# A change to a kernel

A Trainium2 kernel in raw Bass. Each change is traced through the code before it is run; then its result is given, and at the end why.

## The inputs

From the reference program:

~~~python
D_MODEL = 1024
BATCH = 1
SEQ = 128
DEPTH = 2
DEC_BATCH = 1
DEC_SEQ = 1024
PAST_LEN = 128
GRID_W = 64
EPS = 1e-6
N_BRANCH = 3
FN_WIDTH = D_MODEL // 4
FN_GROUPS = 4
POOL_WINDOWS = (2, 4, 8, 16)
POOL_WIDTH = D_MODEL // 4
POOL_GC = POOL_WIDTH // len(POOL_WINDOWS)
N_HEADS = 8
QK_NOPE = D_MODEL // 16
QK_ROPE = D_MODEL // 32
V_DIM = D_MODEL // 16
Q_RANK = D_MODEL // 4
KV_RANK = D_MODEL // 8
ATT_WIDTH = N_HEADS * V_DIM
ROPE_THETA = 10000.0
Q_BLOCK = 128
IN_SIZES = (FN_WIDTH, FN_WIDTH, POOL_WIDTH, POOL_WIDTH, Q_RANK, KV_RANK, QK_ROPE, ATT_WIDTH, N_BRANCH * D_MODEL)
IN_WIDTH = sum(IN_SIZES)
kernel_name = "hybrid_fourier_pool_mla_diffusion_step"
_drawn_inputs = setup_inputs
def setup_inputs(seed: int = 0) -> dict:
    key = jax.random.key(seed)
    ks = jax.random.split(key, 24)
    f32 = jnp.float32
    def nrm(k, shape, s):
        return jax.random.normal(k, shape, f32) * s
    return {
        'x_prompt': nrm(ks[0], (BATCH, SEQ, D_MODEL), 1.0),
        'x_sample': nrm(ks[1], (DEC_BATCH, DEC_SEQ, D_MODEL), 1.0),
        'cache_ckv': nrm(ks[2], (DEC_BATCH, DEPTH, PAST_LEN, KV_RANK), 1.0),
        'cache_krope': nrm(ks[3], (DEC_BATCH, DEPTH, PAST_LEN, QK_ROPE), 1.0),
        'c': nrm(ks[4], (DEC_BATCH, D_MODEL), 1.0),
        'c_ctx': nrm(ks[5], (D_MODEL,), 1.0),
        'norm_g': 1.0 + nrm(ks[6], (DEPTH, D_MODEL), 0.02),
        'w_mod': nrm(ks[7], (DEPTH, D_MODEL, 3 * D_MODEL), 0.5 * D_MODEL ** -0.5),
        'b_mod': nrm(ks[8], (DEPTH, 3 * D_MODEL), 0.01),
        'w_in': nrm(ks[9], (DEPTH, D_MODEL, IN_WIDTH), D_MODEL ** -0.5),
        'pool_w': nrm(ks[10], (DEPTH, len(POOL_WINDOWS), POOL_GC, POOL_GC), POOL_GC ** -0.5),
        'pool_scale': 1.0 + nrm(ks[11], (DEPTH, POOL_WIDTH), 0.02),
        'q_norm_g': 1.0 + nrm(ks[12], (DEPTH, Q_RANK), 0.02),
        'w_q_up': nrm(ks[13], (DEPTH, Q_RANK, N_HEADS * (QK_NOPE + QK_ROPE)), Q_RANK ** -0.5),
        'kv_norm_g': 1.0 + nrm(ks[14], (DEPTH, KV_RANK), 0.02),
        'w_kv_up': nrm(ks[15], (DEPTH, KV_RANK, N_HEADS * (QK_NOPE + V_DIM)), KV_RANK ** -0.5),
        'w_br_a': nrm(ks[16], (DEPTH, FN_WIDTH, D_MODEL), FN_WIDTH ** -0.5),
        'w_br_b': nrm(ks[17], (DEPTH, POOL_WIDTH, D_MODEL), POOL_WIDTH ** -0.5),
        'w_br_c': nrm(ks[18], (DEPTH, ATT_WIDTH, D_MODEL), ATT_WIDTH ** -0.5),
        'w_out': nrm(ks[19], (DEPTH, D_MODEL, D_MODEL), D_MODEL ** -0.5),
        'final_norm_g': 1.0 + nrm(ks[20], (D_MODEL,), 0.02),
    }
def setup_inputs(seed=0):
    import zlib
    import numpy as np
    out = dict(_drawn_inputs(seed))
    spreads = {}
    factors = {'cache_ckv': 8.0,
     'cache_krope': 8.0,
     'norm_g': 2.944,
     'b_mod': 3.979,
     'pool_scale': 8.0,
     'q_norm_g': 8.0,
     'w_q_up': 2.746,
     'kv_norm_g': 2.918,
     'final_norm_g': 2.947}
    for name, (base, spread) in spreads.items():
        noise = np.random.default_rng([zlib.crc32(name.encode()), seed]).standard_normal(out[name].shape)
        drawn = base * np.exp(spread * noise) if base else spread * noise
        out[name] = __import__('jax').numpy.asarray(drawn.astype(out[name].dtype))
    for name, factor in factors.items():
        out[name] = (out[name] * factor).astype(out[name].dtype)
    return out
~~~

## The kernel

This version passes the check below. Parts that the changes do not touch are left out, as marked.

~~~python
import numpy as np
from concourse import mybir
from concourse.alu_op_type import AluOpType as ALU
F32 = mybir.dt.float32
F32R = mybir.dt.float32r
ACT = mybir.ActivationFunctionType
AX = mybir.AxisListType
P = 128
D = 1024
DEPTH = 2
SEQ = 128
LAT = 1024
PAST = 128
TOK = LAT + SEQ
TT = TOK // P
KF = D // P
CH = 384
NCH = TOK // CH
CT = CH // P
HEADS = 8
NOPE, ROPE, VDIM = 64, 32, 64
QR, KVR = 256, 128
KEYS = LAT + PAST + SEQ
KS = KEYS // P
EPS = 1e-6
GRID_W = 64
WINDOWS = (2, 4, 8, 16)
COL_AIN, COL_AZ, COL_BIN, COL_BZ, COL_Q, COL_KV, COL_CZ, COL_G = 0, 256, 512, 768, 1024, 1280, 1440, 1952
LATENT = QR + KVR + 32
TOK_UNITS = tuple((COL_AIN + P * i, P) for i in range(2)) + tuple((COL_Q + P * i, min(P, LATENT - P * i)) for i in range(4))
FEAT_COLS = tuple(COL_BIN + P * i for i in range(2)) + tuple(COL_AZ + P * i for i in range(2)) \
    + tuple(COL_BZ + P * i for i in range(2)) + tuple(COL_CZ + P * i for i in range(4))
PAD = 8
SAMPLE0, PROMPT0, POOLW = PAD, PAD + LAT + 2 * PAD, LAT + SEQ + 4 * PAD
KVW = 224
def make_tables():
    n = np.arange(P)
    def cs(r, length, scale):
        ang = 2 * np.pi * ((n[:, None] * (8 * n[None, :] + r)) % length) / length if length == LAT \
            else 2 * np.pi * ((n[:, None] * n[None, :]) % length) / length
        return np.cos(ang) * scale, np.sin(ang) * scale
# ... lines 42 to 69 left out
    sign = np.tile(np.r_[-np.ones(8), np.ones(8)], 2)
# ... lines 71 to 86 left out
def bank_plan():
    phases = []
    def add(layer, name, first, banks, count):
        phases.append(((layer, name), first, banks, count))
# ... lines 91 to 94 left out
    for l in range(DEPTH):
# ... lines 96 to 101 left out
        add(l, "chan", 0, 6, 6)
        add(l, "attn", 6, 2, len(attention_items()))
        add(l, "score", 0, 5, HEADS * (3 * TT - 2))
        add(l, "mixed", 5, 1, HEADS * GROUPS)
        add(l, "gate", 0, 3, 3 * 3 * KF)
# ... lines 107 to 122 left out
GATE_ROWS = 17
BRANCH_TILES = ((0, 2), (2, 4), (4, 8))
LATER = [(0, m) for m in range(16, 24)] + [(l, m) for l in range(1, DEPTH) for m in range(24)]
OUT_COLS = ((0, 256), (256, 640), (640, 1024))
OUT_TILES = ((4, 6), (0, 3), (3, 6))
OUT_DEST = (0, 1, 2, 3, 4, 5, 0, 1)
NORM_IN_OUT = {5: (0, 0, 3), 6: (0, 3, 6), 7: (0, 6, 8)}
NORM_IN_ROWS = {1: 1, 4: 2}
def later(u):
    units = 3 * KF - 2
    return range(len(LATER) * min(u, units) // units, len(LATER) * min(u + 1, units) // units)
def later_item(n):
    n0 = later(GATE_ROWS)[0]
    return ("later", n) if n < n0 else ("last", n - n0)
TILES = HEADS * TT
GROUPS = 5
K_CHUNKS = ((0, 512), (512, 768), (768, 1280))
K_PLACES = (0, 512, 0)
def parts(m):
    return 1 if m % TT == 8 else 3
def score_item(m, c):
    h, j = divmod(m, TT)
    return h * (3 * TT - 2) + 3 * j + c
STEPS = TILES + 3
PE_STEP = (("turn", 0), ("score", 0), ("mix", 0), ("turn", 1), ("score", 1), ("mix", 1),
           ("turn", 2), ("score", 2), ("mix", 2))
DVE_STEP = (("beside", 0), ("unmix", 0), ("low", 0), ("sum", 0), ("max", 0), ("low", 1),
            ("max", 1), ("low", 2))
GATE_STEPS = (TILES - TT + 2, TILES - TT + 4)
BESIDE_STEPS = (1, 2, 3, 4, 5, 6)
def mix_slots(s):
    slots = [None, None, None]
    h, j = divmod(s, TT)
    if j in (3, 5, 7) and h < HEADS:
        slots[1], slots[2] = (h, (j - 3) // 2, (0, 1)), (h, (j - 3) // 2, (2, 3, 4))
    if j in (4, 6, 8) and h < HEADS:
        slots = [(h, (j - 4) // 2, (5,)), (h, (j - 4) // 2, (6, 7)), (h, (j - 4) // 2, (8,))]
    if h and j == 0:
        slots[1], slots[2] = (h - 1, 3, (0, 1)), (h - 1, 3, (2, 3, 4))
    if h and j == 1:
        slots = [(h - 1, 3, (5,)), (h - 1, 3, (6, 7)), (h - 1, 3, (8,))]
    if h and j == 2:
        slots[1] = (h - 1, 4, (0,))
    return slots
VALUE_PARTS = ((0, 9), (9, 10))
def new_values(s):
    h, j = divmod(s, TT)
    return (h // 2, j - 1) if h % 2 == 0 and 0 < h < HEADS and j in (1, 2) else None
def turned(m, c):
    if not 0 <= m < TILES:
        return None
    if parts(m) == 3:
        return c
    return 0 if c == 2 else None
def mixed_in(s):
    for slot in mix_slots(s):
        if slot and (slot[2][-1] == 8 or slot[1] == 4):
            return slot[:2]
    return None
def beside(s):
    h, j = divmod(s, TT)
    if j in BESIDE_STEPS and h + 1 < HEADS:
        n = BESIDE_STEPS.index(j)
        return [("qk"[n // 3], h + 1, n % 3)]
    return []
def attention_items():
    order = [(kind, 0, i) for kind in "kq" for i in range(3)]
    for s in range(STEPS):
        if 1 <= s <= TILES:
            order += [("t", s - 1, g) for g in range(parts(s - 1))]
        order += beside(s)
    return {key: n for n, key in enumerate(order)}
def hybrid_step(nc, x_prompt, x_sample, cache_ckv, cache_krope, c, c_ctx, norm_g, w_mod, b_mod, w_in,
                pool_w, pool_scale, q_norm_g, w_q_up, kv_norm_g, w_kv_up, w_br_a, w_br_b, w_br_c,
                w_out, final_norm_g, tab, y_prompt, y_sample, new_ckv, new_krope, park_hi, park_lo, rows_mid):
    plan = bank_plan()
    base = 16512
    class Region:
        def __init__(self, start, size):
            self.at, self.end = start, start + size
        def put(self, name, shape, dt=F32):
            t = nc.alloc_sbuf_tensor_at(name, [P] + shape, dt, offset=self.at)
            self.at += (4 * int(np.prod(shape)) + 31) // 32 * 32
            assert self.at <= self.end, name
            return t
# ... lines 208 to 213 left out
    def region(name):
        return Region(*starts[name])
# ... lines 216 to 227 left out
    XB = r.put("branch_high_ab", [2, TOK], F32R)
# ... lines 229 to 256 left out
    BR = region("br").put("branch", [KF, TOK])
    BS = region("br").put("branch_split", [KF, TOK], F32R)
# ... lines 259 to 266 left out
    XH = r.put("xn_high", [KF, TOK], F32R)
    XL = r.put("xn_low", [KF, TOK], F32R)
    r = region("xy")
    qhatT = r.put("qhatT", [2, TOK], F32R)
    V = r.put("values", [KS, HEADS * VDIM])
# ... lines 272 to 278 left out
    XR = r.put("spectrum", [2, 2, 6, P])
    H = region("r2").put("rows", [TT, D])
    Y = region("r2").put("merged", [KF, TOK])
# ... lines 282 to 288 left out
    PT = r.put("probsT", [2, 2, 9, 2 * P], F32R)
# ... lines 290 to 292 left out
    U = r.put("dft_u", [8, 256])
# ... lines 294 to 322 left out
    PS = nc.alloc_psum_tensor("ps", [P, 8, 512], F32)
    sems = {}
    def S(name):
        if name not in sems:
            sems[name] = nc.alloc_semaphore(name)
        return sems[name]
# ... lines 329 to 331 left out
    SMALL = 16 * 13
    attn = attention_items()
    def item(l, phase, n):
        first, banks, start = plan[(l, phase)]
        return first + n % banks, start[n % banks] + n // banks
    def pe_takes(pe, l, phase, n):
        b, use = item(l, phase, n)
        if use:
            pe.wait_ge(bank_free[b], use)
        return b
    def filled(eng, l, phase, n):
        b, use = item(l, phase, n)
        eng.wait_ge(bank_full[b], use + 1)
        return b
    def read_out(eng, l, phase, n):
        b, use = item(l, phase, n)
        eng.wait_ge(bank_free[b], use + 1)
    units = []
    unit_at = {}
    def unit(key, srcs, split, release):
        unit_at[key] = len(units)
        units.append((srcs, split, release))
# ... lines 354 to 357 left out
    def split_unit(key, srcs, dest, release):
        nonlocal n_split
        unit(key, srcs, n_split, None)
        split_plan.append((unit_at[key], dest, last_in.get(dest)))
        last_in[dest] = release
        n_split += 1
    def wcols(w, l, c0, width=P):
        return w[l].rearrange("(k p) n -> p k n", p=P)[:, :, c0:c0 + width]
# ... lines 366 to 393 left out
    def split_dest(d):
        if d >= 6:
            return wlat[:, :, :, P * (d - 6):min(P * (d - 5), LATENT)]
        return bs[:, 4 + d if d < 2 else d - 2]
    def head_columns(h):
        u, c0 = h % 2, h * (NOPE + ROPE)
        yield wq[:, u, :, 0:NOPE + ROPE], wq_low[:, u, :, 0:NOPE + ROPE], wq_raw[:, :, c0:c0 + NOPE + ROPE]
        for a2 in range(2):
            cols = slice(NOPE + ROPE + 16 * a2, NOPE + ROPE + 16 * a2 + 16)
            src = wq_raw[:, :, c0 + NOPE + 16 * a2:c0 + NOPE + 16 * a2 + 16]
            yield (wq[:, u, :, cols].rearrange("p k (f e) -> p k f e", e=8),
                   wq_low[:, u, :, cols].rearrange("p k (f e) -> p k f e", e=8),
                   src.rearrange("p k (f e) -> p k f e", e=8)[:, :, ::-1, :])
    def raw_unit(n):
        if n in in_place:
            return ws_raw[:, in_place[n], 1]
        return raw[:, n % 4, :, 0:units[n][0][0][2].shape[-1]]
    split_no = {u: k for k, (u, _, _) in enumerate(split_plan)}
    split_k = {key: split_no[n] for key, n in unit_at.items() if n in split_no}
    def turned_place(m, gg, part):
        h, j = divmod(m, TT)
        if j == 8:
            return PTp[:, part:part + 1, :]
        return PT[:, (j // 2) % 2, part, 3 * gg:3 * gg + 3, (j % 2) * P:(j % 2) * P + P]
    def pair_values(pair, k0, k1):
        return V[:, k0:k1, pair * P:(pair + 1) * P].rearrange("p k (h v) -> p k h v", h=2)
    def sums_place(m):
        j = m % TT
        return rinvTp[:] if j == 8 else rinvT[:, (j // 2) % 2, (j % 2) * P:(j % 2) * P + P]
    def arrived(eng, n):
        eng.wait_ge(raw_in[n % 4], arrived_at[n])
    def load_units(sp, lo, hi):
        for n in range(lo, hi):
            srcs = units[n][0]
            if n >= 4:
                _, k, release = units[n - 4]
                if k is not None:
                    sp.wait_ge(S("split_low"), k + 1)
                elif len(release) == 1:
                    sp.wait_ge(S("mod_sum"), release[0])
                else:
                    filled(sp, *release)
            for k0, k1, src in srcs:
                sp.dma_start(raw_unit(n)[:, k0:k1, :], src).then_inc(raw_in[n % 4], 16)
    def load_branch(sp, l, u):
        b3, j = divmod(u, KF)
        k0, k1 = BRANCH_TILES[b3]
        sp.dma_start(wbr[:, u % 2, 0:k1 - k0, :], wcols((w_br_a, w_br_b, w_br_c)[b3], l, j * P))\
            .then_inc(S(f"branch_in{u % 2}"), 16)
    def branch_high(k):
        return XB[:, k % 2, :] if k < 4 else BS[:, k - 4, :]
    def rows_arrived(eng, ch, times):
        eng.wait_ge(S(f"rows_in{ch}"), 16 * CT * times)
    def low_done(eng, n):
        eng.wait_ge(S("xn_low_even"), (n + 1) // 2)
        if n // 2:
            eng.wait_ge(S("xn_low_odd"), n // 2)
    Y_PIECES = [(ch, j) for ch in range(NCH) for j in range(KF - 1)] + [(ch, KF - 1) for ch in range(NCH)]
    def y_low_done(eng, l, ch):
        eng.wait_ge(S("y_low"), NCH * KF * l + (18, 22, 24)[ch])
    def cond_parts(c):
        return [(0, 0, CH)] if (c + 1) * CH <= LAT else [(0, 0, LAT - c * CH), (1, LAT - c * CH, CH)]
# ... lines 456 to 458 left out
    def _(sp):
# ... lines 460 to 467 left out
        def load_rows(t):
            sp.dma_start(H[:, t, :], xs[:, t, :] if t < 8 else x_prompt[0]).then_inc(S(f"rows_in{t // CT}"), 16)
# ... lines 470 to 481 left out
        for l in range(DEPTH):
# ... lines 483 to 498 left out
            if l:
                for dst, src in ((q_scale, "q_scale"), (pool_mat, "vec_zero")):
                    sp.dma_start(dst[:], tab[src]).then_inc(S("const_in"), 16)
            sp.wait_ge(S("const_in"), 48 + 32 * l)
            for g in range(4):
                o = 64 * (g % 2)
                sp.dma_start(pool_mat[o:o + 64, g // 2, o:o + 64], pool_w[l, g]).then_inc(S("small_in"), 16)
            load_units(sp, unit_at[("feat", l, 2)], unit_at[("feat", l, 9)] + 1)
            sp.wait_ge(S("lat_ready"), l + 1)
            sp.dma_start(new_ckv[0, l], kvk[:, 9, 0:KVR]).then_inc(S("stored"), 16)
            sp.dma_start(new_krope[0, l], kvk[:, 9, KVR:KVR + ROPE]).then_inc(S("stored"), 16)
            sp.wait_ge(S("parked"), 16 * 6 * (l + 1))
            filled(sp, l, "feat", 29)
            sp.dma_start(seq_dft[:], tab["seq_dft"]).then_inc(S("dft_in"), 16)
            sp.dma_start(chan_dft[:], tab["chan_dft"]).then_inc(S("dft_in"), 16)
            filled(sp, l, "attn", attn[("k", HEADS - 1, 2)])
            load_units(sp, unit_at[("gate", l, 0)], unit_at[("gate", l, 1)] + 1)
            for u in range(2):
                load_branch(sp, l, u)
            def back(full, parked, k0, k1, name, ch=None):
                sl = slice(0, TOK) if ch is None else slice(ch * CH, (ch + 1) * CH)
                sp.dma_start(full[:, k0:k1, sl].bitcast(F32), parked[:, k0:k1, sl]).then_inc(S(name), 16)
            filled(sp, l, "score", (HEADS - 1) * (3 * TT - 2) - 1)
            sp.wait_ge(S("v_ready"), HEADS * (l + 1))
            back(XH, park_hi, 0, KF, "xn_high_back")
            back(XL, park_lo, 3, 4, "xn_back")
            filled(sp, l, "score", HEADS * (3 * TT - 2) - 1)
            back(XL, park_lo, 0, 3, "xn_back")
            back(XL, park_lo, 4, 6, "xn_back")
            filled(sp, l, "attn", attn[("t", TILES - 2, 2)])
            for ch in range(NCH):
                back(XL, park_lo, 6, KF, f"xn_back{ch}", ch)
            at_unit = unit_at[("gate", l, 1)] + 1
            filled(sp, l, "mixed", HEADS * GROUPS - 1)
            for u in range(2, 3 * KF):
# ... lines 534 to 536 left out
                load_units(sp, at_unit, unit_at[("gate", l, u)] + 1)
                at_unit = max(at_unit, unit_at[("gate", l, u)] + 1)
            filled(sp, l, "branch", 3 * (3 * KF - 3) + 2)
            load_branch(sp, l, 3 * KF - 1)
# ... lines 541 to 564 left out
    def _(act):
        a = nc.scalar
        def split_high(key):
            k = split_k[key]
            n, dest, free_after = split_plan[k]
            arrived(act, n)
            if free_after:
                filled(act, *free_after)
            a.activation(split_dest(dest)[:, 0], raw_unit(n), ACT.Copy).then_inc(S("split_high"), 1)
        def squares(l, ch, out=xhat):
            if l and out is not xhat:
                act.wait_ge(S("rows_added"), 3 * TT * l)
            if l * NCH + ch:
                act.wait_ge(S("roots"), l * NCH + ch)
            for tt in range(CT):
                t = ch * CT + tt
                if tt and out is not xhat:
                    act.wait_ge(S("squares"), (l * NCH + ch) * CT + tt)
                if l == 0:
# ... lines 584 to 588 left out
        def roots(l, ch):
            act.wait_ge(S("mean_sq"), l * NCH + ch + 1)
            a.activation(root[:], ssq[:], ACT.Sqrt).then_inc(S("roots"), 1)
# ... lines 592 to 614 left out
        for l in range(DEPTH):
# ... lines 616 to 689 left out
            def exps(m, c):
                if c == 0:
                    act.wait_ge(S("negmax"), l * TILES + m + 1)
                    if m >= 2:
                        filled(act, l, "attn", attn[("t", m - 2, parts(m - 2) - 1)])
                n = score_item(m, c)
                b = filled(act, l, "score", n)
                w = CH if parts(m) == 3 else P
                a.activation((P0, P1)[m % 2][:, c * CH:c * CH + w], PS[:, b, 0:w], ACT.Exp,
                             bias=negmax[:, m % 2:m % 2 + 1], accum_out=partsum[:, m % 2, c:c + 1])\
                    .then_inc(bank_free[b], 1)
            def turned_high(m, gg):
                h, j = divmod(m, TT)
                b = filled(act, l, "attn", attn[("t", m, gg)])
                if m == 0 and gg == 0:
                    act.wait_ge(S("stored"), 32 * (l + 1))
                if gg == 0:
                    if j < 8 and h * 4 + j // 2 >= 2:
                        hh, gr = divmod(h * 4 + j // 2 - 2, 4)
                        filled(act, l, "mixed", hh * GROUPS + gr)
                    if j == 8 and h:
                        filled(act, l, "mixed", h * GROUPS - 1)
                n = parts(m)
                ins = a.activation(turned_place(m, gg, 0), PS[:, b, 0:n * P].rearrange("p (k c) -> p k c", k=n), ACT.Copy)
                if gg == n - 1:
                    if j < 8 and j % 2 == 0 and h * 4 + j // 2 >= 2:
                        hh, gr = divmod(h * 4 + j // 2 - 2, 4)
                        act.wait_ge(S("gated"), (l * HEADS + hh) * GROUPS + gr + 1)
                    if j == 8 and h:
# ... lines 719 to 721 left out
            def lift(hh, gr):
                G = hh * GROUPS + gr
                w = 2 * P if gr < 4 else P
                b = filled(act, l, "mixed", G)
                if l * HEADS * GROUPS + G:
                    act.wait_ge(S("gated"), l * HEADS * GROUPS + G)
                rows = slice(VDIM * (hh % 2), VDIM * (hh % 2) + VDIM)
                lows = slice(VDIM * (1 - hh % 2), VDIM * (1 - hh % 2) + VDIM)
                a.activation(mixed_out[rows, 0:w], PS[lows, b, 0:w], ACT.Copy).then_inc(S("lifted"), 1)
            def beside_high(kind, h, i):
                if kind == "q":
                    sl = slice(i * CH, (i + 1) * CH)
                    read_out(act, l, "attn", attn[(kind, h, i)])
                    if h >= 2 and i == 0:
                        filled(act, l, "score", (h - 1) * (3 * TT - 2) - 1)
                    a.activation(qT[:, h % 2, 0, sl], qtmp[:, i % 2, :], ACT.Copy).then_inc(S("q_high"), 1)
                elif kind == "k":
                    b = filled(act, l, "attn", attn[(kind, h, i)])
                    c0, c1 = K_CHUNKS[i]
                    o = K_PLACES[i]
                    act.wait_ge(S("q_low"), (l * HEADS + h) * 3 + (3 if h else 0))
                    if i == 2:
                        act.wait_ge(S("k_low"), (l * HEADS + h) * 3 + 1)
                    elif l * HEADS + h:
                        act.wait_ge(S("k_low"), (l * HEADS + h) * 3)
                    a.activation(ktmp[0:NOPE, o:o + c1 - c0], PS[0:NOPE, b, 0:c1 - c0], ACT.Copy).then_inc(bank_free[b], 1)
            def values_high(pair, part):
                k0, k1 = VALUE_PARTS[part]
                if pair:
                    filled(act, l, "mixed", 2 * pair * GROUPS - 2 + part)
                else:
                    for n in (KS - 2, KS - 1):
                        read_out(act, l, "val", n)
                    filled(act, l, "seq", 11)
                a.activation(vh[:, k0:k1, 0:4:3, :], pair_values(pair, k0, k1), ACT.Copy).then_inc(S("v_high"), 1)
            for i in range(3):
# ... lines 758 to 762 left out
            for s in range(STEPS):
                if s and mixed_in(s - 1):
                    lift(*mixed_in(s - 1))
                for c in range(3):
                    if turned(s - 1, c) is not None:
                        turned_high(s - 1, turned(s - 1, c))
                    if s < TILES and c < parts(s):
                        exps(s, c)
                    if c == 0 and s:
                        for it in beside(s - 1):
                            if it[0] == "q":
                                beside_high(*it)
                for it in beside(s):
                    if it[0] == "k":
                        beside_high(*it)
                if new_values(s):
                    values_high(*new_values(s))
# ... lines 780 to 782 left out
            def branch_tile_high(k):
                a.activation(branch_high(k), BR[:, k, :], ACT.Copy).then_inc(S("br_high"), 1)
            def branch_weights_high(u):
                k0, k1 = BRANCH_TILES[u // KF]
                act.wait_ge(S(f"branch_in{u % 2}"), 16 * (l * 3 * KF // 2 + u // 2 + 1))
                a.activation(wbr_high[:, u % 2, 0:k1 - k0, :], wbr[:, u % 2, 0:k1 - k0, :], ACT.Copy)\
                    .then_inc(S("wbr_high"), 1)
            act.wait_ge(S("q_low"), HEADS * 3 * (l + 1))
            branch_tile_high(0)
            branch_tile_high(1)
            branch_weights_high(0)
            def y_high(ch, j):
                sl = slice(ch * CH, (ch + 1) * CH)
                if ch == 0 and j == 0:
                    act.wait_ge(S("y_sum"), 48 * l + 45)
                if j == KF - 1:
                    act.wait_ge(S("y_sum"), 48 * l + 45 + ch + 1)
                a.activation(XH[:, j, sl], Y[:, j, sl], ACT.Copy).then_inc(S("y_high"), 1)
# ... lines 801 to 849 left out
    def _(pool):
        g = nc.gpsimd
        def split_low(key):
            k = split_k[key]
            n, dest, _ = split_plan[k]
            pool.wait_ge(S("split_high"), k + 1)
            d = split_dest(dest)
            g.tensor_tensor(d[:, 1], raw_unit(n), d[:, 0].bitcast(F32), ALU.subtract).then_inc(S("split_low"), 1)
        def norm_low(l, ch, f0=0, f1=KF):
            for f in range(f0 + f0 % 2, f1, 2):
                n = l * NCH * KF + ch * KF + f
                pool.wait_ge(S("xn_high"), n + 1)
                sl = slice(ch * CH, (ch + 1) * CH)
                g.tensor_tensor(XL[:, f, sl], vtmp[:, (ch * KF + f) % 3, :], XH[:, f, sl].bitcast(F32),
                                ALU.subtract).then_inc(S("xn_low_even"), 1)
# ... lines 865 to 868 left out
        for l in range(DEPTH):
# ... lines 870 to 904 left out
            def own_done():
                for name, value in done.items():
                    if value:
                        pool.wait_ge(S(name), value)
            def values_low(pair, part):
                own_done()
                done["v_ready"] += 1
                pool.wait_ge(S("v_high"), l * HEADS + 2 * pair + part + 1)
                k0, k1 = VALUE_PARTS[part]
                g.tensor_tensor(vh[:, k0:k1, 1:3, :], pair_values(pair, k0, k1), vh[:, k0:k1, 0:4:3, :].bitcast(F32),
                                ALU.subtract).then_inc(S("v_ready"), 1)
            def q_low(h, i):
                own_done()
                done["q_low"] += 1
                pool.wait_ge(S("q_high"), (l * HEADS + h) * 3 + i + 1)
                sl = slice(i * CH, (i + 1) * CH)
                g.tensor_tensor(qT[:, h % 2, 1, sl], qtmp[:, i % 2, :], qT[:, h % 2, 0, sl].bitcast(F32), ALU.subtract)\
                    .then_inc(S("q_low"), 1)
            def k_split(h, i):
                own_done()
                n = (l * HEADS + h) * 3 + i
                done["k_low"] = n + 1
                read_out(pool, l, "attn", attn[("k", h, i)])
                c0, c1 = K_CHUNKS[i]
                x = ktmp[0:NOPE, K_PLACES[i]:K_PLACES[i] + c1 - c0]
                g.tensor_copy(kT[0:NOPE, h % 2, 0, c0:c1], x).then_inc(S("k_high"), 1)
                pool.wait_ge(S("k_high"), n + 1)
                g.tensor_tensor(kT[0:NOPE, h % 2, 1, c0:c1], x, kT[0:NOPE, h % 2, 0, c0:c1].bitcast(F32), ALU.subtract)\
                    .then_inc(S("k_low"), 1)
            def gated(hh, gr):
                own_done()
                done["gated"] += 1
                G = hh * GROUPS + gr
# ... lines 938 to 947 left out
            def head_weights(h):
                own_done()
                done["wq_ready"] = l * HEADS + h + 1
                filled(pool, l, "attn", attn[("q", h - 2, 2)])
                for hi, lo, src in head_columns(h):
                    ins = g.tensor_copy(hi, src)
                ins.then_inc(S("wq_high"), 1)
                pool.wait_ge(S("wq_high"), l * HEADS + h + 1)
                for hi, lo, src in head_columns(h):
                    ins = g.tensor_tensor(lo, src, hi.bitcast(F32), ALU.subtract)
                ins.then_inc(S("wq_ready"), 1)
# ... lines 959 to 992 left out
            def branch_weights_low(u):
                k0, k1 = BRANCH_TILES[u // KF]
                pool.wait_ge(S("wbr_high"), l * 3 * KF + u + 1)
                g.tensor_tensor(wbr_low[:, u % 2, 0:k1 - k0, :], wbr[:, u % 2, 0:k1 - k0, :],
                                wbr_high[:, u % 2, 0:k1 - k0, :].bitcast(F32), ALU.subtract).then_inc(S("wbr_low"), 1)
            def merged(u, ch):
                q = 3 * (u - KF) + ch
                sl = slice(ch * CH, (ch + 1) * CH)
                read_out(pool, l, "branch", 3 * u + ch)
                if u < 2 * KF:
                    read_out(pool, l, "branch", 3 * (u - KF) + ch)
                else:
                    pool.wait_ge(S("y_sum"), 48 * l + q - 23)
                g.tensor_tensor(Y[:, u % KF, sl], Y[:, u % KF, sl], prod[:, q % 2, :], ALU.add).then_inc(S("y_sum"), 1)
# ... lines 1007 to 1035 left out
    def _(dve):
        v = nc.vector
        def norm_factors(l, ch):
            gch = l * NCH + ch
            dve.wait_ge(S("squares"), CT * (gch + 1))
            v.tensor_scalar(ssq[:], ssq[:], 1.0 / D, EPS, ALU.mult, ALU.add).then_inc(S("mean_sq"), 1)
            dve.wait_ge(S("roots"), gch + 1)
            v.reciprocal(rinv[:], root[:]).then_inc(S("rinv"), 1)
            dve.wait_ge(S("rinv"), gch + 1)
        def norm_rows(ch):
            for tt in range(CT):
                v.tensor_scalar(xhat[:, tt, :], H[:, ch * CT + tt, :], rinv[:, tt:tt + 1], None, ALU.mult)\
                    .then_inc(S("xhat"), 1)
        def final_rows(ch):
            norm_factors(DEPTH, ch)
            if ch == 0:
                dve.wait_ge(S("final_in"), 16)
            for tt in range(CT):
                t = ch * CT + tt
                v.scalar_tensor_tensor(H[:, t, :], H[:, t, :], rinv[:, tt:tt + 1], finalB[:], ALU.mult,
                                       ALU.mult).then_inc(S("y_rows"), 1)
        def norm_dve(l, ch, f0=0, f1=KF):
            for f in range(f0, f1):
                n = ch * KF + f
                read_out(dve, l, "norm", n)
                if l and f == 0:
                    filled(dve, l - 1, "out", 2 * TT + ch * CT + CT - 1)
                sl = slice(ch * CH, (ch + 1) * CH)
                v.tensor_copy(XH[:, f, sl], vtmp[:, n % 3, :]).then_inc(S("xn_high"), 1)
                if f % 2:
                    dve.wait_ge(S("xn_high"), l * NCH * KF + n + 1)
                    v.tensor_tensor(XL[:, f, sl], vtmp[:, n % 3, :], XH[:, f, sl].bitcast(F32), ALU.subtract)\
                        .then_inc(S("xn_low_odd"), 1)
        def later_modulation(n):
            l, m = LATER[n]
            b = filled(dve, 0, *later_item(n))
            if n:
                dve.wait_ge(S("mod_ready"), n)
            v.tensor_reduce(mod_pair[:], PS[:, b, 0:2 * P].rearrange("p (c m) -> p c m", c=2), AX.X, ALU.add)\
                .then_inc(bank_free[b], 1)
            read_out(dve, 0, *later_item(n))
            v.tensor_tensor(modT[:, l % 2, m, :], mod_pair[:], vecT[:, 24 * l + m:24 * l + m + 1].broadcast_to([P, 2]),
                            ALU.add).then_inc(S("mod_ready"), 1)
        def mod_products(n):
            nu = unit_at[("later", n)]
            arrived(dve, nu)
            for k in range(KF):
                for cond in range(2):
                    acc = mod_sums[:, n % 2, cond, :]
                    w = raw[:, nu % 4, k, :]
                    if k == 0:
                        v.tensor_scalar(acc, w, silu_c[:, k, cond:cond + 1], None, ALU.mult).then_inc(S("mod_sum"), 1)
                    else:
                        dve.wait_ge(S("mod_sum"), 16 * n + 2 * k + cond - 1)
                        v.scalar_tensor_tensor(acc, w, silu_c[:, k, cond:cond + 1], acc, ALU.mult, ALU.add)\
                            .then_inc(S("mod_sum"), 1)
        def scales(l):
            for cond in range(2):
                ins = v.scalar_tensor_tensor(scaleT[:, :, cond], modT[:, l % 2, 8:16, cond], 1.0,
                                             vecT[:, 48 + 8 * l:56 + 8 * l], ALU.add, ALU.mult)
            ins.then_inc(S("scale_ready"), 1)
# ... lines 1097 to 1111 left out
        for l in range(DEPTH):
# ... lines 1113 to 1221 left out
                    ins = v.tensor_tensor(lo, src, hi.bitcast(F32), ALU.subtract)
                ins.then_inc(S("wq_ready"), 1)
            for n in range(4):
                b = filled(dve, l, "turn", 10 + n)
                w = min(CH, KEYS - CH * n)
                sl = slice(CH * n, CH * n + w)
                dve.wait_ge(S("kr_high"), 4 * l + n + 1)
                v.tensor_tensor(kT[NOPE:, 0, 1, sl], PS[NOPE:, b, 0:w], kT[NOPE:, 0, 0, sl].bitcast(F32), ALU.subtract)\
                    .then_inc(bank_free[b], 1)
            def query_values(h, i):
                b = filled(dve, l, "attn", attn[("q", h, i)])
                n = (l * HEADS + h) * 3 + i
                if n > 1:
                    dve.wait_ge(S("q_low"), n - 1 if i else n)
                if i == 0:
                    dve.wait_ge(S("k_low"), (l * HEADS + h) * 3 + (0 if h else 3))
                sl = slice(i * CH, (i + 1) * CH)
                v.tensor_tensor(qtmp[:, i % 2, :], PS[:, b, 0:CH], q_scale[:, sl], ALU.mult).then_inc(bank_free[b], 1)
            for n in range(6):
                kt, part = n // 3, n % 3
                b = filled(dve, l, "chan", n)
                z = BR[:, kt, 0:LAT].rearrange("p (m r) -> p r m", r=8)
                pb = PS[:, b, :].rearrange("p (r m) -> p r m", r=4)
                if part == 0:
                    ins = v.tensor_tensor(z[:, 0:4, :], pb, z[:, 0:4, :], ALU.mult)
                elif part == 1:
                    v.tensor_tensor(z[:, 4, :], pb[:, 0, :], z[:, 4, :], ALU.mult)
                    for r3 in range(3):
                        ins = v.tensor_tensor(z[:, 5 + r3, :], pb[:, 1 + r3, ::-1], z[:, 5 + r3, :], ALU.mult)
                else:
                    zp = BR[:, kt, LAT:TOK]
                    ins = v.tensor_tensor(zp, PS[:, b, 0:P], zp, ALU.mult)
                ins.then_inc(bank_free[b], 1)
            for i in range(3):
                query_values(0, i)
            def maxes(m, c):
                b = filled(dve, l, "score", score_item(m, c))
                w = CH if parts(m) == 3 else P
                v.tensor_reduce(partmax[:, m % 2, c:c + 1], PS[:, b, 0:w], AX.X, ALU.max).then_inc(S("partmax"), 1)
            def negmaxes(m):
                dve.wait_ge(S("partmax"), l * HEADS * (3 * TT - 2) + score_item(m, parts(m) - 1) + 1)
                if m >= 2:
                    read_out(dve, l, "score", score_item(m - 2, parts(m - 2) - 1))
                v.tensor_reduce(negmax[:, m % 2:m % 2 + 1], partmax[:, m % 2, 0:parts(m)], AX.X, ALU.max, negate=True)\
                    .then_inc(S("negmax"), 1)
            def turned_low(m, gg):
                b = filled(dve, l, "attn", attn[("t", m, gg)])
                dve.wait_ge(S("pt_high"), l * HEADS * (3 * TT - 2) + score_item(m, gg) + 1)
                n = parts(m)
                v.tensor_tensor(turned_place(m, gg, 1), PS[:, b, 0:n * P].rearrange("p (k c) -> p k c", k=n),
                                turned_place(m, gg, 0).bitcast(F32), ALU.subtract).then_inc(bank_free[b], 1)
            def sum_inverses(m):
                read_out(dve, l, "score", score_item(m, parts(m) - 1))
                g = l * TILES + m
                v.tensor_reduce(rowsum[:, m % 2:m % 2 + 1], partsum[:, m % 2, 0:parts(m)], AX.X, ALU.add)\
                    .then_inc(S("rowsum"), 1)
                dve.wait_ge(S("rowsum"), g + 1)
                if m >= 2:
                    filled(dve, l, "attn", attn[("t", m - 2, parts(m - 2) - 1)])
                v.reciprocal(sum_inv[:, m % 2:m % 2 + 1], rowsum[:, m % 2:m % 2 + 1]).then_inc(S("sum_inv"), 1)
            def unmix(hh, gr):
                G = hh * GROUPS + gr
                g = l * HEADS * GROUPS + G
                w = 2 * P if gr < 4 else P
                b = filled(dve, l, "mixed", G)
                dve.wait_ge(S("lifted"), g + 1)
                rows = slice(VDIM * (hh % 2), VDIM * (hh % 2) + VDIM)
                v.tensor_tensor(mixed_out[rows, 0:w], PS[rows, b, 0:w], mixed_out[rows, 0:w], ALU.add)\
                    .then_inc(bank_free[b], 1)
            maxes(0, 0)
            maxes(0, 1)
            for s in range(STEPS):
                if s < TILES:
                    maxes(s, parts(s) - 1)
                    negmaxes(s)
                for what, c in DVE_STEP:
                    if what == "sum" and 1 <= s <= TILES:
                        sum_inverses(s - 1)
                    if what == "unmix" and s and mixed_in(s - 1):
                        unmix(*mixed_in(s - 1))
                    if what == "beside" and s:
                        for kind, hh, i in beside(s - 1):
                            if kind == "q":
                                query_values(hh, i)
                    if what == "max" and s + 1 < TILES and c < parts(s + 1) - 1:
                        maxes(s + 1, c)
                    if what == "low" and turned(s - 1, c) is not None:
                        turned_low(s - 1, turned(s - 1, c))
            unmix(*mixed_in(STEPS - 1))
            def split_low_beside(key):
                k = split_k[key]
                n, dest, _ = split_plan[k]
                dve.wait_ge(S("split_high"), k + 1)
                dve.wait_ge(S("split_low"), k)
                d = split_dest(dest)
                v.tensor_tensor(d[:, 1], raw_unit(n), d[:, 0].bitcast(F32), ALU.subtract).then_inc(S("split_low"), 1)
            def y_low(ch, j):
                sl = slice(ch * CH, (ch + 1) * CH)
                dve.wait_ge(S("y_high"), l * NCH * KF + Y_PIECES.index((ch, j)) + 1)
                v.tensor_tensor(XL[:, j, sl], Y[:, j, sl], XH[:, j, sl].bitcast(F32), ALU.subtract)\
                    .then_inc(S("y_low"), 1)
            def branch_tile_low(k):
                dve.wait_ge(S("br_high"), KF * l + k + 1)
                v.tensor_tensor(BS[:, k, :], BR[:, k, :], branch_high(k).bitcast(F32), ALU.subtract)\
                    .then_inc(S("br_low"), 1)
            def gated_product(u, ch):
                n = u * 3 + ch
                read_out(dve, l, "gate", n)
                b = filled(dve, l, "branch", n)
                if u < KF:
                    dst = Y[:, u, ch * CH:(ch + 1) * CH]
                else:
                    q = n - 3 * KF
                    if q >= 2:
                        dve.wait_ge(S("y_sum"), 48 * l + q - 1)
                    dst = prod[:, q % 2, :]
                v.tensor_tensor(dst, PS[:, b, 0:CH], sig[:, ch, :], ALU.mult).then_inc(bank_free[b], 1)
# ... lines 1339 to 1395 left out
    def _(pe):
        mm = nc.tensor.matmul
        def three_pass(out, wh, wl, xh, xl, first, last):
            mm(out, wh, xh, start=first, stop=False)
            mm(out, wh, xl, start=False, stop=False)
            return mm(out, wl, xh, start=False, stop=last)
        def mod_item(m):
            b = pe_takes(pe, 0, "mod", m)
            nu = unit_at[("mod", 0, m)]
            arrived(pe, nu)
            for k in range(KF):
                ins = mm(PS[0:2, b, 0:P], silu_c[:, k, :], raw[:, nu % 4, k, :], start=(k == 0), stop=(k == KF - 1))
            ins.then_inc(bank_full[b], 1)
        def mod_rows(n):
            b = pe_takes(pe, 0, *later_item(n))
            pe.wait_ge(S("mod_sum"), 16 * (n + 1))
            for cond in range(2):
                ins = nc.tensor.transpose(PS[:, b, cond * P:(cond + 1) * P], mod_sums[:, n % 2, cond, :], ident[:])
            ins.then_inc(bank_full[b], 1)
        def norm_turn(l, ch, f0, f1):
            if f0 == 0:
                pe.wait_ge(S("xhat"), 9 * l + CT * (ch + 1))
            for f in range(f0, f1):
                b = pe_takes(pe, l, "norm", ch * KF + f)
                for tt in range(CT):
                    ins = nc.tensor.transpose(PS[:, b, tt * P:(tt + 1) * P], xhat[:, tt, f * P:(f + 1) * P], ident[:])
                ins.then_inc(bank_full[b], 1)
# ... lines 1423 to 1434 left out
        for l in range(DEPTH):
# ... lines 1436 to 1449 left out
            def columns(phase, l, u, ch, n):
                b = pe_takes(pe, l, phase, n)
                sl = slice(ch * CH, (ch + 1) * CH)
                weights = split_dest(split_plan[split_k[(phase, l, u)]][1])
                for k in range(KF):
                    ins = three_pass(PS[:, b, 0:CH], weights[:, 0, k, :], weights[:, 1, k, :], XH[:, k, sl],
                                     XL[:, k, sl], k == 0, k == KF - 1)
                ins.then_inc(bank_full[b], 1)
            def pool_products():
                pe.wait_ge(S("small_in"), SMALL * (l + 1))
                for n in range(6):
                    kt, ch = n // 3, n % 3
                    pe.wait_ge(S("pooled"), 4 * l + 2 * kt + 2)
                    b = pe_takes(pe, l, "pool", n)
                    for cond, c0, c1 in cond_parts(ch):
                        o = SAMPLE0 + ch * CH if cond == 0 else PROMPT0 - c0
                        ins = mm(PS[:, b, c0:c1], pool_mat[:, kt, :], binp[:, kt, o + c0:o + c1], start=True, stop=True)
                    ins.then_inc(bank_full[b], 1)
# ... lines 1468 to 1474 left out
            def turn_keys(first, c0):
                for n in range(4):
                    b = pe_takes(pe, l, "turn", first + n)
                    for s in range(3 * n, min(3 * n + 3, KS)):
                        ins = nc.tensor.transpose(PS[:, b, (s - 3 * n) * P:(s - 3 * n + 1) * P], kvk[:, s, c0:c0 + P], ident[:])
                    ins.then_inc(bank_full[b], 1)
# ... lines 1481 to 1535 left out
            for n in range(6):
# ... lines 1537 to 1549 left out
                ins.then_inc(bank_full[b], 1)
            def scores(m, c):
                h, j = divmod(m, TT)
                if j % CT == 0 and c == 0:
                    pe.wait_ge(S("q_low"), (l * HEADS + h) * 3 + j // CT + 1)
                if j == 0 and c == 0:
                    pe.wait_ge(S("k_low"), (l * HEADS + h) * 3 + 3)
                    for n in (range(10, 14) if h == 0 else ()):
                        read_out(pe, l, "turn", n)
                    if h == 1:
                        pe.wait_ge(S("kr_ready"), l + 1)
                u = h % 2
                qs = slice(j * P, (j + 1) * P)
                ks = slice(9 * P, 10 * P) if j == 8 else slice(c * CH, (c + 1) * CH)
                b = pe_takes(pe, l, "score", score_item(m, c))
                three_pass(PS[:, b, 0:P if j == 8 else CH], qT[:, u, 0, qs], qT[:, u, 1, qs], kT[:, u, 0, ks],
                           kT[:, u, 1, ks], True, True).then_inc(bank_full[b], 1)
            def turn(m, gg):
                read_out(pe, l, "score", score_item(m, gg))
                b = pe_takes(pe, l, "attn", attn[("t", m, gg)])
                for q in range(parts(m)):
                    ins = nc.tensor.transpose(PS[:, b, q * P:(q + 1) * P],
                                              (P0, P1)[m % 2][:, (3 * gg + q) * P:(3 * gg + q + 1) * P], ident[:])
                if gg == parts(m) - 1:
                    pe.wait_ge(S("sum_inv"), l * TILES + m + 1)
                    ins = nc.tensor.transpose(PS[:, b, CH:CH + P], sum_inv[:, m % 2:m % 2 + 1].broadcast_to([P, P]), ident[:])
                ins.then_inc(bank_full[b], 1)
            def mix(hh, gr, kts):
                G = hh * GROUPS + gr
# ... lines 1579 to 1584 left out
                for kt in kts:
                    if kt % 3 == 0:
                        for j in ((2 * gr, 2 * gr + 1) if gr < 4 else (8,)):
                            read_out(pe, l, "attn", attn[("t", hh * TT + j, kt // 3)])
                    if gr < 4:
                        sl, xh, xl = kt, PT[:, gr % 2, 0, kt, :], PT[:, gr % 2, 1, kt, :]
                    else:
                        sl, xh, xl = 9, PTp[:, 0, :], PTp[:, 1, :]
                    last = kt == 8 or gr == 4
                    vhl = vh[:, sl, 2 * (hh % 2):2 * (hh % 2) + 2, :].rearrange("p a v -> p (a v)")
                    mm(PS[:, b, 0:w], vhl, xh, start=(kt == 0 or gr == 4), stop=False)
                    ins = mm(PS[:, b, 0:w], vhl, xl, start=False, stop=last)
                if last:
# ... lines 1598 to 1600 left out
            for c in range(3):
                scores(0, c)
            def gate_high(ch):
                if ch == 0:
                    pe.wait_ge(S("split_low"), split_k[("gate", l, 0)] + 1)
                    pe.wait_ge(S("xn_high_back"), 16 * (l + 1))
                b = pe_takes(pe, l, "gate", ch)
                for part in range(2):
                    for k in range(KF):
                        mm(PS[:, b, 0:CH], bs[:, 4, part, k, :], XH[:, k, ch * CH:(ch + 1) * CH],
                           start=(part == 0 and k == 0), stop=False)
            def gate_low(ch):
                b = item(l, "gate", ch)[0]
                for k in range(KF):
                    ins = mm(PS[:, b, 0:CH], bs[:, 4, 0, k, :], XL[:, k, ch * CH:(ch + 1) * CH], start=False,
                             stop=(k == KF - 1))
                ins.then_inc(bank_full[b], 1)
            for s in range(STEPS):
                if s > TILES:
                    gate_high(s - TILES)
                for what, c in PE_STEP:
                    if s == TILES and (what, c) == ("mix", 1):
                        gate_high(0)
                    if what == "score" and s + 1 < TILES and c < parts(s + 1):
                        scores(s + 1, c)
                    if what == "turn" and turned(s - 1, c) is not None:
                        turn(s - 1, turned(s - 1, c))
                    if what == "mix" and mix_slots(s)[c]:
                        mix(*mix_slots(s)[c])
                for it in beside(s):
                    beside_pe(*it)
            def gate_rows(n):
                cond, hf = n // 2, n % 2
                if n == 0:
                    pe.wait_ge(S("mod_ready"), 8 if l == 0 else len(LATER))
                b = pe_takes(pe, l, "gbc", n)
                for q in range(4):
                    f = 16 + 4 * hf + q
                    ins = nc.tensor.transpose(PS[:, b, q * P:(q + 1) * P],
                                              modT[:, l % 2, f, cond:cond + 1].broadcast_to([P, P]), ident[:])
                ins.then_inc(bank_full[b], 1)
# ... lines 1642 to 1668 left out
            for p in range(3):
                pe.wait_ge(S("split_low"), split_k[("out", l, (1, 4, 7)[p])] + 1)
                w = bs[:, OUT_TILES[p][0]:OUT_TILES[p][1]]
                for t in range(TT):
# ... lines 1673 to 1680 left out
                    if l + 1 < DEPTH and p == 2 and t in NORM_IN_OUT:
                        norm_turn(l + 1, *NORM_IN_OUT[t])
    block_cm.__exit__(None, None, None)
_INS = ["x_prompt", "x_sample", "cache_ckv", "cache_krope", "c", "c_ctx", "norm_g", "w_mod", "b_mod", "w_in",
        "pool_w", "pool_scale", "q_norm_g", "w_q_up", "kv_norm_g", "w_kv_up", "w_br_a", "w_br_b", "w_br_c",
        "w_out", "final_norm_g"]
_OUTS = [(1, SEQ, D), (1, LAT, D), (1, DEPTH, SEQ, KVR), (1, DEPTH, SEQ, ROPE)]
def kernel(**inputs):
# ... lines 1689 to 1694 left out
    for name in _INS:
        a = _np.ascontiguousarray(inputs[name])
        arrays[f"in_{name}"] = a
        args.append(nc.dram_tensor(f"in_{name}", a.shape, _mybir.dt.from_np(a.dtype), kind="ExternalInput").ap())
    for name, a in make_tables().items():
        a = _np.ascontiguousarray(a, dtype=_np.float32)
        arrays[f"tab_{name}"] = a
        tab[name] = nc.dram_tensor(f"tab_{name}", a.shape, _mybir.dt.float32, kind="ExternalInput").ap()
    outs = [nc.dram_tensor(f"out_{i}", s, _mybir.dt.float32, kind="ExternalOutput").ap() for i, s in enumerate(_OUTS)]
    park = [nc.dram_tensor(n, s, _mybir.dt.float32).ap()
# ... lines 1705 to 1709 left out
~~~

## The check

Each version is built for the chip and then run in the instruction-level simulator with its race detector on. The run must end, and the outputs must be finite and agree with the reference within bounds. A version can fail by a data race, a semaphore race, a deadlock, NaN or inf, wrong values, a read of memory that it has not written, or a refusal by the build. The simulator fills memory that was never written with NaN and refuses most reads of bytes that still belong to an earlier tile.

## Change 1, to the kernel above

~~~diff
--- before.py
+++ after.py
@@ -150,6 +150,23 @@
             ("max", 1), ("low", 2))
 GATE_STEPS = (TILES - TT + 2, TILES - TT + 4)
 BESIDE_STEPS = (1, 2, 3, 4, 5, 6)
+def score_slot(s, c):
+    h, j = divmod(s, TT)
+    if j < TT - 2:
+        return (s + 1, c) if s + 1 < TILES else None
+    m = (h + 1) * TT
+    slots = [(m - 1, 0), (m, 0), (m, 1)] if j == TT - 2 else [(m, 2), None, None]
+    return slots[c] if slots[c] and slots[c][0] < TILES else None
+def max_slots(s):
+    h, j = divmod(s, TT)
+    m = (h + 1) * TT
+    if j == TT - 2:
+        slots = [(s, 2), (m - 1, 0), (m, 0)]
+    elif j == TT - 1:
+        slots = [None, (m, 1), (m, 2)]
+    else:
+        slots = [(s, 2) if j or not s else None, (s + 1, 0), (s + 1, 1)]
+    return [it if it and it[0] < TILES else None for it in slots]
 def mix_slots(s):
     slots = [None, None, None]
     h, j = divmod(s, TT)
@@ -183,7 +200,7 @@
     h, j = divmod(s, TT)
     if j in BESIDE_STEPS and h + 1 < HEADS:
         n = BESIDE_STEPS.index(j)
-        return [("qk"[n // 3], h + 1, n % 3)]
+        return [("kq"[n // 3], h + 1, n % 3)]
     return []
 def attention_items():
     order = [(kind, 0, i) for kind in "kq" for i in range(3)]
@@ -511,7 +528,7 @@
             filled(sp, l, "feat", 29)
             sp.dma_start(seq_dft[:], tab["seq_dft"]).then_inc(S("dft_in"), 16)
             sp.dma_start(chan_dft[:], tab["chan_dft"]).then_inc(S("dft_in"), 16)
-            filled(sp, l, "attn", attn[("k", HEADS - 1, 2)])
+            filled(sp, l, "attn", attn[("q", HEADS - 1, 2)])
             load_units(sp, unit_at[("gate", l, 0)], unit_at[("gate", l, 1)] + 1)
             for u in range(2):
                 load_branch(sp, l, u)
@@ -739,7 +756,7 @@
                     b = filled(act, l, "attn", attn[(kind, h, i)])
                     c0, c1 = K_CHUNKS[i]
                     o = K_PLACES[i]
-                    act.wait_ge(S("q_low"), (l * HEADS + h) * 3 + (3 if h else 0))
+                    act.wait_ge(S("q_low"), (l * HEADS + h) * 3)
                     if i == 2:
                         act.wait_ge(S("k_low"), (l * HEADS + h) * 3 + 1)
                     elif l * HEADS + h:
@@ -1234,7 +1251,7 @@
                 if n > 1:
                     dve.wait_ge(S("q_low"), n - 1 if i else n)
                 if i == 0:
-                    dve.wait_ge(S("k_low"), (l * HEADS + h) * 3 + (0 if h else 3))
+                    dve.wait_ge(S("k_low"), (l * HEADS + h) * 3 + 3)
                 sl = slice(i * CH, (i + 1) * CH)
                 v.tensor_tensor(qtmp[:, i % 2, :], PS[:, b, 0:CH], q_scale[:, sl], ALU.mult).then_inc(bank_free[b], 1)
             for n in range(6):
@@ -1291,8 +1308,9 @@
             maxes(0, 0)
             maxes(0, 1)
             for s in range(STEPS):
+                if max_slots(s)[0]:
+                    maxes(*max_slots(s)[0])
                 if s < TILES:
-                    maxes(s, parts(s) - 1)
                     negmaxes(s)
                 for what, c in DVE_STEP:
                     if what == "sum" and 1 <= s <= TILES:
@@ -1303,8 +1321,8 @@
                         for kind, hh, i in beside(s - 1):
                             if kind == "q":
                                 query_values(hh, i)
-                    if what == "max" and s + 1 < TILES and c < parts(s + 1) - 1:
-                        maxes(s + 1, c)
+                    if what == "max" and max_slots(s)[1 + c]:
+                        maxes(*max_slots(s)[1 + c])
                     if what == "low" and turned(s - 1, c) is not None:
                         turned_low(s - 1, turned(s - 1, c))
             unmix(*mixed_in(STEPS - 1))
@@ -1621,8 +1639,8 @@
                 for what, c in PE_STEP:
                     if s == TILES and (what, c) == ("mix", 1):
                         gate_high(0)
-                    if what == "score" and s + 1 < TILES and c < parts(s + 1):
-                        scores(s + 1, c)
+                    if what == "score" and score_slot(s, c):
+                        scores(*score_slot(s, c))
                     if what == "turn" and turned(s - 1, c) is not None:
                         turn(s - 1, turned(s - 1, c))
                     if what == "mix" and mix_slots(s)[c]:
~~~

### Trace

1. The hunks in order.
 - New `score_slot` and `max_slots`: pure schedules for `scores` (PE, score banks 0-4) and `maxes` (DVE, `partmax`).
 - `beside`: the next head's k items come before its q items, shifting the attn item order (banks 6-7).
 - SP: the wait before the gate and branch loads becomes `("q", HEADS - 1, 2)`.
 - ACT `beside_high`, k: the `q_low` wait is `(l*HEADS+h)*3` for all heads.
 - DVE `query_values`: the `k_low` wait is `+ 3` for all heads.
 - DVE loop: `maxes` follows `max_slots`. PE loop: `scores` follows `score_slot`.

2. Score coverage and order.
 - s=0..6 gives tiles 1..7, three parts each.
 - s=7 gives (8,0),(9,0),(9,1), items 24, 25, 26. s=8 gives (9,2), item 27. s=9 gives tile 10, items 28-30.
 - Last head: s=70 gives (71,0), and the tile 72 slots are None. s=71 gives None. s=72..74 have s+1 >= 72, so None.
 - Each item is issued once, in `score_item` order, as the bank counts need.

3. Max coverage.
 - The preamble does (0,0),(0,1), and s=0 slot 0 does (0,2).
 - s=7: (7,2),(8,0),(9,0). s=8: None,(9,1),(9,2). s=9: `j or not s` is false, so None, then (10,0),(10,1). s=10: (10,2).
 - s=70: (70,2),(71,0), then tile 72 is None. s=71: all None. s=72: j=0 with s nonzero gives None.
 - `negmaxes(8)` waits for 25 and `negmaxes(9)` for 28, both issued before. The single DVE queue increments `partmax` in item order.

4. Can score banks deadlock?
 - Item n needs n-5 freed by `exps`. Step 7: 24 needs 19 (6,1), 25 needs 20 (6,2), 26 needs 21 (7,0).
 - ACT does `exps(7,0)` after `turned_high(6,0)`, which PE served with turn 0 of the same step; `negmaxes(7)` opens DVE step 7. So 26 is reachable.
 - Step 8: 27 needs 22 (7,1). Step 9: 28, 29, 30 need (7,2), (8,0), (9,0). The last is the usual pattern, the current tile's first exp before slot 2. No cycle.

5. Does `maxes(9,0)` overwrite `partmax[:, 1, 0]` while `negmaxes(7)` still reads it?
 - Formerly `sum_inverses(s-1)` ordered this kind of reuse through `read_out`. Here it only covers tile 6.
 - `DVE_STEP` has ("low",1) before ("max",1). `turned_low(6,1)` waits on `pt_high` for (6,1).
 - ACT runs `turned_high(6,0)`, `exps(7,0)`, `turned_high(6,1)`, and `exps(7,0)` waits `negmax` >= 8, the end of `negmaxes(7)`. The `pt_high` wait therefore carries it, and the write is ordered.
 - `maxes(8,0)` uses row 0, last read by `negmaxes(6)`, and `sum_inverses(6)` in the same step covers that. (10,0) at step 9 follows `sum_inverses(8)`.

6. PSUM sharing of the early tile. `exps(9,c)` needs `negmaxes(9)`, which follows all `maxes(9,*)`. PE reuses a bank only after the exp's `bank_free`. ACT and DVE never meet in one score bank.

7. Are q and k of head 1 ready at PE step 7?
 - `scores(9,0)` wants `q_low` >= 4 and `k_low` >= 6.
 - `BESIDE_STEPS` gives k0,k1,k2 at steps 1,2,3 and q0,q1,q2 at 4,5,6. ACT copies k2 at the end of step 3; DVE evacuates q0 at step 5.
 - `scores(12,0)`, at s=11, wants `q_low` >= 5. q1 is DVE step 6. Nothing in the visible chain needs the rest of PE step 7.
 - `kr_ready` is wanted one step earlier. Its increment is in left-out lines.

8. `qtmp` and `ktmp` guard each other, as their crossed waits suggest.
 - Head h k copy: `q_low` >= 3(lH+h), all previous head q subtracts, which follow their `q_high` reads. Head 1: 3. Head 2: 6. Layer 1, head 0: 24.
 - Head h q: `k_low` >= 3(lH+h)+3, all three k splits. Head 1: 6.
 - Within k, chunk 2 reuses place 0 after `k_low` +1, and chunk 1 uses 512-768. Head 0 keeps its former values, since k already came first there. Coherent.

9. Does `k_split(h)` overwrite `kT[:, h % 2]` while head h-2 scores read it? The old path passed through `q_high`'s score wait. Now:
 - k(2,0) is issued by PE at the end of step 10, long after item 24 at step 7.
 - The Trainium skill's TensorE page says matmuls complete in program order, so `bank_full` of k(2,0) covers those reads. ACT `filled`, its `bank_free` and pool `read_out` carry it on.
 - The same covers `qT`, whose explicit wait also remains.

10. Attn banks. Step 1: t(0,0..2), k(1,0). Step 2: t(1,1) needs k(1,0) freed, which ACT does at the end of step 1 without needing a later PE item. `attention_items` uses the same `beside`, so all counts move together. The k(2,0) copy at step 10 wants `q_low` >= 6; q(1,2) was evacuated at DVE step 7.

11. Pool side. The loop placing `head_weights`, `q_low`, `k_split` and `gated` is left out. `head_weights(h)` waits for q(h-2,2), now three steps later. Only a call inside head h-3, around steps 3-5 and before `gated`, could choke. A call in head h-2 or later finds it filled. Not decidable from the print.

12. The SP wait.
 - q(7,2) is issued at PE step 60 and is the last beside item, so PE is done with the up-projection weights.
 - `query_values(7,2)` reads `q_scale` at DVE step 61, after that fill. Could `wbr` or a gate raw unit lie on `q_scale`? It is reloaded for l=1, so something replaces it; the addresses are left out.
 - `XH` and `XL` serve the feat phase, for which `q_scale` is loaded, so they are unlikely to be its partner. `wbr` cannot be excluded. The doubt stays open without a printed line behind it.
 - The gate split at step 65 comes after step 60, so the loads are not too late.

13. Weighing. Scores and maxes are complete and ordered, the k/q waits swap consistently, and banks make progress. The riskiest new access is `maxes(9,0)` on `partmax` row 1, closed by the `pt_high` wait in `turned_low(6,1)`. The remaining risk is the unseen pool loop and the placement of `q_scale`. The forecast is that the version passes.

Verdict before the run: it passes the check (chance of passing: 77 in 100).

### Result

The version passed the check. It also gave the right result on a Trainium2 chip.

## Why change 1 passed

A near version failed with a data race:

~~~text
RaceCondition: Single-core race (core 0)
READ(kT_93) without proper synchronization with prior op WRITE(xn_high_89) that updates xn_high_back to 16, but this READ only waited on xn_high_back >= 0. The prior op is SDMA packets on HWDGE queue of SP (qSPDynamicHW) engines 0,1,2,3,4,5,6,7,8,9,10,11,12,13,14,15 (#78 on engine 0).
Prior Instruction I-255 :  SP DMACopy wait:S[v_ready]>=8 out=[dt.float32@xn_high_89_set:[[9216, 128], [1, 9216]]] in=[dt.float32@park_high_set:[[9216, 128], [1, 9216]]] queue=qSPDynamicHW mode=Copy oob_is_err=True cce_op=AluOpType.bypass single_packet=False ant_dge_precooked=True  update:S[xn_high_back]+=16
[cut]
~~~

From that version to this one:

~~~diff
--- before.py
+++ after.py
@@ -154,5 +154,5 @@
     h, j = divmod(s, TT)
     if j < TT - 2:
-        return s + 1, c
+        return (s + 1, c) if s + 1 < TILES else None
     m = (h + 1) * TT
     slots = [(m - 1, 0), (m, 0), (m, 1)] if j == TT - 2 else [(m, 2), None, None]
~~~

The tail of the PE loop is where the change could most easily break. `STEPS` is 75, so the loop runs three steps past the last tile, 71. At s = 72, 73 and 74 `j` is 0, 1 and 2, so `score_slot` takes its first branch. `(s + 1, c) if s + 1 < TILES else None` returns None there.

The near version had `return s + 1, c`. At s = 72 it issued `scores(73, 0)`, where `h` is 8 and `u` is 0. With `j` = 1, neither the `q_low` nor the `k_low` wait applies. It read `kT[:, 0]`, whose last real user is head 6. SP restores `XH` once score item 174, head 6's last, is filled and `v_ready` is high enough. The message names that DMA (`wait:S[v_ready]>=8`, output `xn_high_89_set`) against a READ of `kT_93`, so the two share bytes. PE first waits on `xn_high_back` in `gate_high(0)`, at `("mix", 1)`. That is after score slots 0 and 1, which fits ">= 0" in the message.

The old loop guarded itself with `s + 1 < TILES`; the new function must do so. The rule comes from the code and the message: no read of `kT[:, 0]` may follow the release that lets `XH` return. Head 7 still reads `kT[:, 1]` after it. The real scores and maxes each remain issued once and in item order.

The trace in hindsight. The forecast was right. Step 2 decided it: "s=72..74 have s+1 >= 72, so None" is exactly the guard the near version lacked, though the step did not name the `XH` restore behind it. The counts in steps 3 to 10 are correct. Step 4 has one loose phrase: `maxes(7, 2)` opens DVE step 7 and `negmaxes(7)` follows it, which does no harm because PE issued that item in step 6.

Step 12 has false words: "the feat phase, for which `q_scale` is loaded". The printed reader of `q_scale` is `query_values`, in attention.

Step 5 rests on the left-out `pt_high` increment. Step 8 infers from waits that `qtmp` and `ktmp` share bytes. Steps 7, 11 and 12 leave `kr_ready`, the pool loop and the address of `q_scale` open. The pass shows no fault there in the simulated run, and the chip gave the right result.

To carry over. When a loop's inline bound such as `s + 1 < TILES` moves into a schedule function, evaluate every branch at the drain steps beyond the last tile, and check which buffers have already been released to a DMA by then.
